# Reordering the recurrent-branch, merge and output-projection phases of the layer schedule so that they overlap

A Trainium2 kernel in Tile, reviewed for correctness before it was run.

## The reference

~~~python
import math
import jax, jax.numpy as jnp
from jax import lax
import numpy as np
D_MODEL = 1024
BATCH = 1
SEQ = 512
DEPTH = 2
CTX_LEN = 256
GRID_W = 64
EPS = 1e-6
BRANCH_W = 512
N_BRANCH = 3
CONV_K = 4
DK_A = 128
H_A = BRANCH_W // DK_A
W_A = H_A * DK_A
CHUNK = 64
W_B = BRANCH_W
NB_B = 8
BW_B = W_B // NB_B
RGLRU_C = 8.0
DH_C = 128
H_C = BRANCH_W // DH_C
W_C = H_C * DH_C
WIN_R = 8
WIN_C = 16
QCB = 16
KCB = 32
ROPE_BASE = 10000.0
SPLIT_SIZES = (3 * W_A, W_A, 2 * H_A, 2 * H_A, W_B, W_B, 3 * W_C, W_C, N_BRANCH * D_MODEL)
N_IN = sum(SPLIT_SIZES)
kernel_name = "hybrid_gdn_rglru_natten_prefix_trunk"
def rms_norm(x, g):
    xf = x.astype(jnp.float32)
    y = xf * lax.rsqrt(jnp.mean(xf * xf, axis=-1, keepdims=True) + EPS)
    return (y * g.astype(jnp.float32)).astype(x.dtype)
def l2_normalize(x):
    xf = x.astype(jnp.float32)
    return (xf * lax.rsqrt(jnp.sum(xf * xf, axis=-1, keepdims=True) + EPS)).astype(x.dtype)
def same(t):
    return t
def flip_seq(t):
    return jnp.flip(t, axis=1)
def conv_centred(x, w):
    k = w.shape[0]
    return lax.conv_general_dilated(
        x, w[:, None, :], window_strides=(1,), padding=[(k // 2, k - 1 - k // 2)],
        dimension_numbers=("NWC", "WIO", "NWC"), feature_group_count=x.shape[-1])
def axial_rope(x, rows, cols):
    half = x.shape[-1] // 2
    quarter = half // 2
    inv_freq = ROPE_BASE ** (-jnp.arange(quarter, dtype=jnp.float32) / quarter)
    def rotate(xa, pos):
        ang = pos.astype(jnp.float32)[:, None] * inv_freq
        cos = jnp.cos(ang)[None, :, None, :].astype(x.dtype)
        sin = jnp.sin(ang)[None, :, None, :].astype(x.dtype)
        x1, x2 = xa[..., :quarter], xa[..., quarter:]
        return jnp.concatenate([x1 * cos - x2 * sin, x2 * cos + x1 * sin], axis=-1)
    return jnp.concatenate([rotate(x[..., :half], rows), rotate(x[..., half:], cols)], axis=-1)
def gated_delta_rule(q, k, v, g, beta, s0):
    out_dtype = v.dtype
    bsz, length, heads, dk = q.shape
    dv = v.shape[-1]
    n = length // CHUNK
    f32 = jnp.float32
    def blocks(t):
        t = t.astype(f32).reshape(bsz, n, CHUNK, heads, *t.shape[3:])
        return jnp.moveaxis(t, (1, 3), (0, 2))
    qb, kb, vb, gb, bb = blocks(q), blocks(k), blocks(v), blocks(g), blocks(beta)
    gc = jnp.cumsum(gb, axis=-1)
    idx = jnp.arange(CHUNK)
    incl = idx[:, None] >= idx[None, :]
    strict = idx[:, None] > idx[None, :]
    diff = gc[..., :, None] - gc[..., None, :]
    decay = jnp.where(incl, jnp.exp(jnp.where(incl, diff, 0.0)), 0.0)
    k_beta = kb * bb[..., None]
    a_mat = jnp.where(strict, jnp.einsum("nbhid,nbhjd->nbhij", k_beta, kb) * decay, 0.0)
    lhs = a_mat + jnp.eye(CHUNK, dtype=f32)
    rhs = jnp.concatenate([vb * bb[..., None], k_beta * jnp.exp(gc)[..., None]], axis=-1)
    sol = lax.linalg.triangular_solve(lhs, rhs, left_side=True, lower=True, unit_diagonal=True)
    w_v, w_k = sol[..., :dv], sol[..., dv:]
    qk = jnp.einsum("nbhid,nbhjd->nbhij", qb, kb) * decay
    q_dec = qb * jnp.exp(gc)[..., None]
    k_tail = kb * jnp.exp(gc[..., -1:] - gc)[..., None]
    g_tail = jnp.exp(gc[..., -1])
    def step(s, xs):
        wv, wk, qk_c, qd, kt, gt = xs
        u = wv - jnp.einsum("bhik,bhkv->bhiv", wk, s)
        o = jnp.einsum("bhik,bhkv->bhiv", qd, s) + jnp.einsum("bhij,bhjv->bhiv", qk_c, u)
        s = s * gt[..., None, None] + jnp.einsum("bhik,bhiv->bhkv", kt, u)
        return s, o
    s_final, o = lax.scan(step, s0.astype(f32), (w_v, w_k, qk, q_dec, k_tail, g_tail))
    o = jnp.moveaxis(o, (0, 2), (1, 3)).reshape(bsz, length, heads, dv)
    return o.astype(out_dtype), s_final
def gdn_bidirectional(lat, ctx):
    ql, kl, vl, gl, bl = lat
    qc, kc, vc, gc, bc = ctx
    s0 = jnp.zeros((ql.shape[0], H_A, DK_A, DK_A), jnp.float32)
    outs_lat, outs_ctx = [], []
    for d in range(2):
        f = flip_seq if d == 1 else same
        oc, sc = gated_delta_rule(f(qc), f(kc), f(vc), f(gc[:, :, d]), f(bc[:, :, d]), s0)
        ol, _ = gated_delta_rule(f(ql), f(kl), f(vl), f(gl[:, :, d]), f(bl[:, :, d]), sc)
        outs_lat.append(f(ol))
        outs_ctx.append(f(oc))
    return outs_lat[0] + outs_lat[1], outs_ctx[0] + outs_ctx[1]
def block_diag_linear(x, w, b):
    xb = x.reshape(*x.shape[:-1], NB_B, BW_B)
    return jnp.einsum("blnd,nde->blne", xb, w).reshape(x.shape) + b
def rglru(x, wa, ba, wx, bx, lam, h0):
    xf = x.astype(jnp.float32)
    r = jax.nn.sigmoid(block_diag_linear(xf, wa, ba))
    i = jax.nn.sigmoid(block_diag_linear(xf, wx, bx))
    log_a = -RGLRU_C * r * jax.nn.softplus(-lam.astype(jnp.float32))
    a = jnp.exp(log_a)
    b = jnp.sqrt(-jnp.expm1(2.0 * log_a)) * (i * xf)
    b = b.at[:, 0].add(a[:, 0] * h0)
    def combine(lhs, rhs):
        a1, b1 = lhs
        a2, b2 = rhs
        return a1 * a2, a2 * b1 + b2
    _, h = lax.associative_scan(combine, (a, b), axis=1)
    return h
def rglru_bidirectional(x_lat, x_ctx, wa, ba, wx, bx, lam):
    h0 = jnp.zeros((x_lat.shape[0], W_B), jnp.float32)
    outs_lat, outs_ctx = [], []
    for d in range(2):
        f = flip_seq if d == 1 else same
        h_ctx = rglru(f(x_ctx), wa[d], ba[d], wx[d], bx[d], lam[d], h0)
        h_lat = rglru(f(x_lat), wa[d], ba[d], wx[d], bx[d], lam[d], h_ctx[:, -1])
        outs_lat.append(f(h_lat))
        outs_ctx.append(f(h_ctx))
    return outs_lat[0] + outs_lat[1], outs_ctx[0] + outs_ctx[1]
def neighbourhood_attention(q, k, v, k_ctx, v_ctx, rpb):
    bsz, s_len, heads, dh = q.shape
    rows = s_len // GRID_W
    wr = min(WIN_R, rows)
    ncb = GRID_W // QCB
    scale = dh ** -0.5
    q_cols = np.arange(GRID_W).reshape(ncb, QCB)
    kc_idx = np.clip(np.arange(ncb) * QCB - WIN_C // 2, 0, GRID_W - KCB)[:, None] + np.arange(KCB)
    win_c0 = np.clip(q_cols - WIN_C // 2, 0, GRID_W - WIN_C)
    col_ok = (kc_idx[:, None, :] >= win_c0[..., None]) & (kc_idx[:, None, :] < win_c0[..., None] + WIN_C)
    dc = np.clip(kc_idx[:, None, :] - q_cols[..., None], -(WIN_C - 1), WIN_C - 1) + WIN_C - 1
    rpb_cols = rpb[:, :, dc].astype(jnp.float32)
    qg = jnp.moveaxis(q.reshape(bsz, rows, ncb, QCB, heads, dh), 1, 0)
    kg = k.reshape(bsz, rows, GRID_W, heads, dh)
    vg = v.reshape(bsz, rows, GRID_W, heads, dh)
    n_loc = wr * KCB
    def row_block(args):
        r, qr = args
        r0 = jnp.clip(r - WIN_R // 2, 0, rows - wr)
        kr = lax.dynamic_slice_in_dim(kg, r0, wr, axis=1)[:, :, kc_idx]
        vr = lax.dynamic_slice_in_dim(vg, r0, wr, axis=1)[:, :, kc_idx]
        s_loc = jnp.einsum("bnqhd,bwnkhd->bhnqwk", qr, kr).astype(jnp.float32) * scale
        dr = r0 + jnp.arange(wr) - r + WIN_R - 1
        bias = jnp.transpose(jnp.take(rpb_cols, dr, axis=1), (0, 2, 3, 1, 4))
        s_loc = jnp.where(col_ok[:, :, None, :], s_loc + bias, -jnp.inf)
        s_loc = s_loc.reshape(bsz, heads, ncb, QCB, n_loc)
        s_ctx = jnp.einsum("bnqhd,bchd->bhnqc", qr, k_ctx).astype(jnp.float32) * scale
        p = jax.nn.softmax(jnp.concatenate([s_loc, s_ctx], axis=-1), axis=-1).astype(v.dtype)
        p_loc = p[..., :n_loc].reshape(bsz, heads, ncb, QCB, wr, KCB)
        return (jnp.einsum("bhnqwk,bwnkhd->bnqhd", p_loc, vr)
                + jnp.einsum("bhnqc,bchd->bnqhd", p[..., n_loc:], v_ctx))
    o = lax.map(row_block, (jnp.arange(rows), qg))
    return jnp.moveaxis(o, 0, 1).reshape(bsz, s_len, heads, dh)
def context_attention(q, k, v):
    s = jnp.einsum("bqhd,bkhd->bhqk", q, k).astype(jnp.float32) * (q.shape[-1] ** -0.5)
    p = jax.nn.softmax(s, axis=-1).astype(v.dtype)
    return jnp.einsum("bhqk,bkhd->bqhd", p, v)
def hybrid_mixer(h_lat, h_ctx, rows_idx, cols_idx, w_in, conv_a, a_log, dt_bias, onorm_a,
                 conv_b, conv_b_bias, lru_wa, lru_ba, lru_wx, lru_bx, lru_lam, rpb,
                 w_branch, w_out, with_ctx_out):
    split_at = tuple(int(i) for i in np.cumsum(SPLIT_SIZES)[:-1])
    p_lat = jnp.split(h_lat @ w_in, split_at, axis=-1)
    p_ctx = jnp.split(h_ctx @ w_in, split_at, axis=-1)
    def gdn_inputs(p, rotate):
        qkv, beta_logit, alpha_logit = p[0], p[2], p[3]
        bsz, length, _ = qkv.shape
        qkv = jax.nn.silu(conv_centred(qkv, conv_a)).reshape(bsz, length, 3, H_A, DK_A)
        q, k, v = l2_normalize(qkv[:, :, 0]), l2_normalize(qkv[:, :, 1]), qkv[:, :, 2]
        if rotate:
            q, k = axial_rope(q, rows_idx, cols_idx), axial_rope(k, rows_idx, cols_idx)
        beta = jax.nn.sigmoid(beta_logit).reshape(bsz, length, 2, H_A)
        g = -jnp.exp(a_log) * jax.nn.softplus(alpha_logit.reshape(bsz, length, 2, H_A) + dt_bias)
        return q * DK_A ** -0.5, k, v, g, beta
    def gdn_out(o, gate):
        bsz, length = o.shape[:2]
        return rms_norm(o, onorm_a).reshape(bsz, length, W_A) * jax.nn.silu(gate)
    oa_lat, oa_ctx = gdn_bidirectional(gdn_inputs(p_lat, True), gdn_inputs(p_ctx, False))
    hb_lat, hb_ctx = rglru_bidirectional(conv_centred(p_lat[4], conv_b) + conv_b_bias,
                                         conv_centred(p_ctx[4], conv_b) + conv_b_bias,
                                         lru_wa, lru_ba, lru_wx, lru_bx, lru_lam)
    def lru_out(h, gate):
        return h.astype(gate.dtype) * jax.nn.silu(gate)
    def split_heads(t):
        bsz, length, _ = t.shape
        return t.reshape(bsz, length, 3, H_C, DH_C)
    qkv_lat, qkv_ctx = split_heads(p_lat[6]), split_heads(p_ctx[6])
    oc_lat = neighbourhood_attention(qkv_lat[:, :, 0], qkv_lat[:, :, 1], qkv_lat[:, :, 2],
                                     qkv_ctx[:, :, 1], qkv_ctx[:, :, 2], rpb)
    def attn_out(o, gate):
        bsz, length = o.shape[:2]
        return o.reshape(bsz, length, W_C) * jax.nn.silu(gate)
    def merge(ya, yb, yc, gate_logits):
        gates = jax.nn.sigmoid(gate_logits.reshape(*gate_logits.shape[:-1], N_BRANCH, D_MODEL))
        merged = (gates[..., 0, :] * (ya @ w_branch[0])
                  + gates[..., 1, :] * (yb @ w_branch[1])
                  + gates[..., 2, :] * (yc @ w_branch[2]))
        return merged @ w_out
    y_lat = merge(gdn_out(oa_lat, p_lat[1]), lru_out(hb_lat, p_lat[5]),
                  attn_out(oc_lat, p_lat[7]), p_lat[8])
    if not with_ctx_out:
        return y_lat, None
    oc_ctx = context_attention(qkv_ctx[:, :, 0], qkv_ctx[:, :, 1], qkv_ctx[:, :, 2])
    y_ctx = merge(gdn_out(oa_ctx, p_ctx[1]), lru_out(hb_ctx, p_ctx[5]),
                  attn_out(oc_ctx, p_ctx[7]), p_ctx[8])
    return y_lat, y_ctx
def setup_inputs(seed: int = 0) -> dict:
    key = jax.random.key(seed)
    ks = jax.random.split(key, 24)
    f32 = jnp.float32
    def nrm(k, shape, s):
        return jax.random.normal(k, shape, f32) * s
    dt = jnp.exp(jax.random.uniform(ks[11], (DEPTH, 2, H_A), f32, math.log(1e-3), math.log(1e-1)))
    lam_a = jax.random.uniform(ks[19], (DEPTH, 2, W_B), f32, 0.9, 0.999) ** (1.0 / RGLRU_C)
    return {
        "x": nrm(ks[0], (BATCH, SEQ, D_MODEL), 1.0),
        "c": nrm(ks[1], (BATCH, D_MODEL), 1.0),
        "ctx": nrm(ks[2], (BATCH, CTX_LEN, D_MODEL), 1.0),
        "c_ctx": nrm(ks[3], (D_MODEL,), 1.0),
        "w_mod": nrm(ks[4], (DEPTH, D_MODEL, 3 * D_MODEL), 0.5 * D_MODEL ** -0.5),
        "b_mod": nrm(ks[5], (DEPTH, 3 * D_MODEL), 0.02),
        "g_pre": 1.0 + nrm(ks[6], (DEPTH, D_MODEL), 0.02),
        "g_post": 1.0 + nrm(ks[7], (DEPTH, D_MODEL), 0.02),
        "w_in": nrm(ks[8], (DEPTH, D_MODEL, N_IN), D_MODEL ** -0.5),
        "conv_a": nrm(ks[9], (DEPTH, CONV_K, 3 * W_A), CONV_K ** -0.5),
        "a_log": jnp.log(jax.random.uniform(ks[10], (DEPTH, 2, H_A), f32, 1.0, 16.0)),
        "dt_bias": dt + jnp.log(-jnp.expm1(-dt)),
        "onorm_a": 1.0 + nrm(ks[12], (DEPTH, DK_A), 0.02),
        "conv_b": nrm(ks[13], (DEPTH, CONV_K, W_B), CONV_K ** -0.5),
        "conv_b_bias": nrm(ks[14], (DEPTH, W_B), 0.02),
        "lru_wa": nrm(ks[15], (DEPTH, 2, NB_B, BW_B, BW_B), BW_B ** -0.5),
        "lru_ba": nrm(ks[16], (DEPTH, 2, W_B), 0.02),
        "lru_wx": nrm(ks[17], (DEPTH, 2, NB_B, BW_B, BW_B), BW_B ** -0.5),
        "lru_bx": nrm(ks[18], (DEPTH, 2, W_B), 0.02),
        "lru_lam": jnp.log(lam_a) - jnp.log1p(-lam_a),
        "rpb": nrm(ks[20], (DEPTH, H_C, 2 * WIN_R - 1, 2 * WIN_C - 1), 0.02),
        "w_branch": nrm(ks[21], (DEPTH, N_BRANCH, BRANCH_W, D_MODEL), BRANCH_W ** -0.5),
        "w_out": nrm(ks[22], (DEPTH, D_MODEL, D_MODEL), D_MODEL ** -0.5),
    }
def reference(x, c, ctx, c_ctx, w_mod, b_mod, g_pre, g_post, w_in, conv_a, a_log, dt_bias,
              onorm_a, conv_b, conv_b_bias, lru_wa, lru_ba, lru_wx, lru_bx, lru_lam, rpb,
              w_branch, w_out):
    s_len = x.shape[1]
    pos = jnp.arange(s_len)
    rows_idx, cols_idx = pos // GRID_W, pos % GRID_W
    silu_c = jax.nn.silu(c)
    silu_cc = jax.nn.silu(c_ctx)
    for l in range(DEPTH):
        last = l == DEPTH - 1
        shift_l, scale_l, gate_l = jnp.split(silu_c @ w_mod[l] + b_mod[l], 3, axis=-1)
        shift_c, scale_c, gate_c = jnp.split(silu_cc @ w_mod[l] + b_mod[l], 3, axis=-1)
        h_lat = rms_norm(x, g_pre[l]) * (1.0 + scale_l[:, None]) + shift_l[:, None]
        h_ctx = rms_norm(ctx, g_pre[l]) * (1.0 + scale_c) + shift_c
        y_lat, y_ctx = hybrid_mixer(h_lat, h_ctx, rows_idx, cols_idx, w_in[l], conv_a[l], a_log[l],
                                    dt_bias[l], onorm_a[l], conv_b[l], conv_b_bias[l], lru_wa[l],
                                    lru_ba[l], lru_wx[l], lru_bx[l], lru_lam[l], rpb[l],
                                    w_branch[l], w_out[l], not last)
        x = x + gate_l[:, None] * rms_norm(y_lat, g_post[l])
        if not last:
            ctx = ctx + gate_c * rms_norm(y_ctx, g_post[l])
    return x
_drawn_inputs = setup_inputs
def setup_inputs(seed=0):
    import zlib
    import numpy as np
    out = dict(_drawn_inputs(seed))
    spreads = {}
    factors = {'g_pre': 5.693,
     'g_post': 6.897,
     'a_log': 2.768,
     'onorm_a': 8.0,
     'lru_ba': 8.0,
     'lru_bx': 8.0,
     'rpb': 34.112}
    for name, (base, spread) in spreads.items():
        noise = np.random.default_rng([zlib.crc32(name.encode()), seed]).standard_normal(out[name].shape)
        drawn = base * np.exp(spread * noise) if base else spread * noise
        out[name] = __import__('jax').numpy.asarray(drawn.astype(out[name].dtype))
    for name, factor in factors.items():
        out[name] = (out[name] * factor).astype(out[name].dtype)
    return out
~~~

## The kernel before

This version passed the check below.

Parts that the change does not touch are left out, as marked.

~~~python
import math
from contextlib import ExitStack
import numpy as np
import concourse.bass as bass
import concourse.tile as tile
from concourse import mybir
F32 = mybir.dt.float32
F16 = mybir.dt.float16
F32R = mybir.dt.float32r
I32 = mybir.dt.int32
AF = mybir.ActivationFunctionType
OP = mybir.AluOpType
PSUM = bass.MemoryType.PSUM
P = 128
D = 1024
KD = D // P
SEQ = 512
CTX = 256
NT = SEQ + CTX
LT = SEQ // P
TT = NT // P
DEPTH = 2
EPS = 1e-6
NH = 4
GAP = 2
FETCH = 2.0
ORDERED = {mybir.EngineType.PE, mybir.EngineType.DVE, mybir.EngineType.Activation, mybir.EngineType.Pool}
LAT = 0.2
SLACK = -0.2
FINE = ("k", "q", "v", "g")
SH = 16.0
SW = 128.0
UN = 1.0 / (SH * SW)
ORDER_F = (4, 5, 0, 1, 2, 3)
ORDER_R = (5, 4, 3, 2, 1, 0)
NEG = -1.0e30
RGLRU_C = 8.0
ATT = 1.0 / math.sqrt(128.0)
# ... lines 39 to 41 left out
class Flow:
    def __init__(self):
        self.now, self.tasks = 0.0, []
        self.free, self.ready, self.used, self.near = {}, {}, {}, {}
        self.banks, self.kept, self.wire, self.ring = [None] * 5, set(), 0.0, []
        self.spent, self.touch, self.sp, self.pool = set(), {}, 0.0, []
    def spawn(self, gen, rank, delay=0.0):
        t = Task(gen, rank, self.now + delay)
        self.tasks.append(t)
        return t
    def run(self):
        while self.tasks:
            best = None
            for t in self.tasks:
                if t.gate is not None:
                    if not t.gate():
                        continue
                    t.gate, t.at = None, max(t.at, self.now)
                key = (0, t.rank, t.at) if t.at <= self.now else (1, t.at, t.rank)
                if best is None or key < best[0]:
                    best = (key, t)
            t = best[1]
            self.now = max(self.now, t.at)
            try:
                w = next(t.gen)
# ... lines 67 to 72 left out
            else:
                t.at = self.now + max(w, 0.0)
    def note(self, eng, op, args, kw):
        aps = [x for x in list(args) + list(kw.values()) if isinstance(x, bass.AP)]
        ins = aps[1:]
        n = max(math.prod(x.shape[1:]) for x in aps)
        start = max([self.free.get(eng, 0.0)] + [self.ready.get(x.name, 0.0)
                                                  - (LAT / 2 if self.near.get(x.name) == eng else 0.0) for x in ins])
        for x in ins:
            if x.space == PSUM and self.touch.get(x.name, (eng,))[0] != eng:
                start = max(start, self.touch[x.name][1] + LAT)
        if eng == "act":
            us = (n / 1200.0 + 0.09 + 0.09 * sum(isinstance(kw.get(x), bass.AP) for x in ("scale", "bias"))
                  + 0.2 * (kw.get("accum_out") is not None) + 0.1 * (AF.Identity in args))
        elif op == "tensor_tensor_scan":
            us = n / 480.0 + 0.11
        elif eng == "pool":
            us = (n / 510.0 + 0.1 if n < 512 else n / 375.0) if op == "tensor_tensor" else n / 1000.0 + 0.12
        else:
            fast = (op == "tensor_scalar" and all(x.space == aps[0].space for x in ins)
                    or all(x.dtype == F16 for x in aps))
            us = n / (1920.0 if fast else 960.0) + 0.07 + 0.06 * sum(x.shape[1:] == (1,) for x in ins)
        if eng == "dve" and sum(x.space != PSUM for x in ins if x.shape[1:] != (1,)) > 1:
            us += 0.35 * any(a < start + us and b > start for a, b in self.pool)
        end = self.free[eng] = start + us
        self.last = (start, us)
        if eng == "pool" and us > 0.25:
            self.pool = self.pool[-20:] + [(start, end)]
        for x in ins:
# ... lines 102 to 104 left out
        for x in (aps[0], kw.get("accum_out")):
            if x is not None:
                self.ready[x.name] = end + LAT
                self.near[x.name] = eng
    def sooner(self, n, src):
        r = self.ready.get(src.name, 0.0)
        return (max(self.free.get("dve", 0.0), r) + n / 960.0 + 0.07
                < max(self.free.get("act", 0.0), r) + n / 1200.0 + 0.09)
    def fetched(self, dst, ring=False):
        at = max(self.now, self.sp)
        if ring:
            i = self.ring.index(dst.name)
# ... lines 117 to 123 left out
    def freed(self, *names):
        for n in names:
            if n not in self.spent:
                yield lambda: n in self.spent
            yield self.used.get(n, 0.0) - self.now
    def product(self, dst, us):
        self.now += us
        self.ready[dst.name] = self.now + LAT
        self.near[dst.name] = "pe"
    def until(self, *tiles, slack=SLACK):
        return max(self.ready.get(t.name, 0.0) for t in tiles) - self.now - slack
    def bank_free(self, i):
        t = self.banks[i]
        if t is None:
            return 0.0
        return 1e9 if t in self.kept else self.used.get(t, self.now + 1.5)
    def room(self, n=1):
        while True:
            d = sorted(self.bank_free(i) for i in range(len(self.banks)))[n - 1] - self.now
            if d <= 0:
                return
# ... lines 145 to 153 left out
class Engine:
    def __init__(self, flow, name, eng):
        self.flow, self.name, self.eng = flow, name, eng
    def __getattr__(self, op):
# ... lines 158 to 161 left out
        return call
def ended(*tasks):
    return lambda: all(t.done for t in tasks)
def schedule(l):
# ... lines 166 to 168 left out
    kqv = [[(w, hd) for w in "kqv"] for hd in range(NH)]
    za = [("za", i) for i in range(NH)]
    s = [a0[0], z[0], a0[1], z[1], a0[2], z[2], a0[3], z[3], a0[4], kqv[0][0], a0[5]]
    s += kqv[0][1:] + kqv[1] + kqv[2]
    s += [a1[0], kqv[3][0], a1[1], kqv[3][1], a1[2], kqv[3][2], a1[3], za[0], a1[4], za[1], a1[5], ("merge",)]
    s += [("g", 2, m) for m in range(KD)] + [za[2], za[3], ("lru",)]
    for j in range(4):
        s += [("xb", j), ("zb", j)]
    s += [("g", 0, m) for m in range(KD)] + [("out",)] + [("g", 1, m) for m in range(KD)]
    return s
def chunk_of(t):
    if t[0] == "a":
        return {"q": 0, "k": 4, "v": 8}[t[2]] + 2 * t[1] + t[3]
    if t[0] == "g":
        return 40 + 8 * t[1] + t[2]
    return {"za": 12, "xb": 16, "zb": 20, "q": 24, "k": 28, "v": 32, "z": 36}[t[0]] + t[1]
def build(tc, A, out):
    nc = tc.nc
    es = ExitStack()
    fl = Flow()
    V, S, G = (Engine(fl, n, e) for n, e in (("dve", nc.vector), ("act", nc.scalar), ("pool", nc.gpsimd)))
    def pool(name, bufs=1, space=None):
        kw = {"space": space} if space is not None else {}
        return es.enter_context(tc.tile_pool(name=name, bufs=bufs, **kw))
    cons = pool("cons")
    lay = pool("lay", 2)
    wp = pool("wp", 2)
    hp = pool("hp")
    yp = pool("yp", 2)
    small = pool("small", 3)
    plat = pool("plat", 2, PSUM)
# ... lines 200 to 214 left out
    def lat_t(name):
        t = plat.tile([P, SEQ], F32, tag="lat", name=name)
        lats.append(t.name)
        return t
    def ctx_t(name):
        t = pctx.tile([P, CTX], F32, tag="ctx", name=name + "c")
# ... lines 221 to 224 left out
    def pst(name, shape, dt=F32, keep=False):
        t = pot.tile(shape, dt, tag="ot", name=name)
        fl.hold(t, keep)
        return t
    ident = cons.tile([P, P], F32, name="ident")
    cc = cons.tile([P, KD, 2], F32, name="cc")
    sel4 = cons.tile([P, 4], F32, name="sel4")
# ... lines 232 to 235 left out
    ident16 = cons.tile([P, P], F16, name="ident16")
    C = {}
    def raw_t(shape, name):
        t = wp.tile(shape, F32, tag="raw", name=name, bufs=3)
        fl.ring.append(t.name)
        return t
    def load_consts():
        for name, shape, dt in (("cos", [P, LT, P], F32), ("sin", [P, LT, P], F32), ("lm", [P, 2, 2, P], F16),
                                ("lmc", [P, 5, 2, 64], F16), ("bd", [P, P], F16)):
            C[name] = cons.tile(shape, dt, name=name)
            nc.sync.dma_start(C[name], A[name])
        t = raw_t([P, 5, P], "tri")
        nc.sync.dma_start(t, A["tri"])
        C["tri"] = cons.tile([P, 5, P], F32R, name="trir")
# ... lines 250 to 254 left out
    def const_t(name, shape, v, dt=F32):
        t = cons.tile(shape, dt, name=name)
# ... lines 257 to 261 left out
    def rsqrt(dst, v, n, tag):
        yg = small.tile([P, 2, n], F32, tag=tag + "y", name=tag + "y")
        t = small.tile([P, n], F32, tag=tag + "t", name=tag + "t")
# ... lines 265 to 273 left out
    def softplus(dst, z, n, tag):
        w = small.tile([P, n], F32, tag=tag + "w", name=tag + "w", bufs=1)
        s = small.tile([P, n], F32, tag=tag + "s", name=tag + "s", bufs=1)
        q = small.tile([P, n], F32, tag=tag + "q", name=tag + "q", bufs=1)
        p = small.tile([P, n], F32, tag=tag + "p", name=tag + "p", bufs=1)
# ... lines 279 to 292 left out
    class Weights:
# ... lines 294 to 308 left out
        def split(self, pool_=None):
            if self.raw:
# ... lines 311 to 313 left out
                kw = {"bufs": 3 if pool_.name == "n0" else 1} if pool_ else {}
                if self.more is not None and not pool_:
                    self.n += 1
                    if self.n % 2:
                        pool_ = self.more
                        kw = {"bufs": 2}
                hi = (pool_ or wp).tile([P, nk, P], F16, tag="whi", name=f"whi_{key[1]}", **kw)
                lo = (pool_ or wp).tile([P, nk, P], F16, tag="wlo", name=f"wlo_{key[1]}", **kw)
# ... lines 322 to 332 left out
        def take(self, key):
            yield lambda: self.pair and self.pair[0][3]
            hi, lo, k, _ = self.pair.pop(0)
            assert k == key, (k, key)
# ... lines 337 to 344 left out
        def widen(self, pool_):
            self.more = pool_
            if pool_ is not None:
                self.ahead()
    W = Weights()
    def seg(dst, off, w, ks, nk, xs, a, b, ahead=False):
        hi, lo = w
        for k in ks:
            for part in range(2):
                mm(dst[:, a - off:b - off], hi[:, k, :], xs(part, k, a, b), start=(k == 0 and part == 0), stop=False)
                yield 0.0
            if ahead and k == 0:
                W.ahead()
        yield fl.until(lo)
# ... lines 359 to 378 left out
    sc = cons.tile([P, KD, 32], F32, name="sc")
# ... lines 380 to 399 left out
    def mod_tiles(l, out_):
        out_["cond"] = lay.tile([P, KD, 3], F32, tag="cond", name=f"cond{l}")
        nc.sync.dma_start(out_["cond"], A["cond"][l])
        out_["sa"] = lay.tile([P, KD, 2], F32, tag="sa", name=f"sa{l}")
        out_["sb"] = lay.tile([P, KD, 2], F32, tag="sb", name=f"sb{l}")
    def mod_cols(l, out_, row, k0, n):
# ... lines 406 to 410 left out
        t = small.tile([P, 4, 2, 2], F32, tag="modt", name="modt", bufs=1)[:, :n]
# ... lines 412 to 433 left out
    def gate_rows(l, pp, wp_, out_, rowt):
        row = rowt()
        nc.sync.dma_start(row, A["b_gate"][l])
        def fin(pm):
            V.tensor_tensor(row, pm, row, OP.add)
            fl.drop(pm)
            gg = pp.tile([P, 2, D], F32, name="gg")
# ... lines 441 to 457 left out
        def load(l, part, i):
            t = wp_.tile([P, 2, 2, 256], F32, tag="wm", name="wm", bufs=2)
# ... lines 460 to 463 left out
    def tile_rstd(ss, dst, scale, tag):
        v = small.tile([P, 1], F32, tag=tag + "v", name=tag + "v")
        V.scalar_tensor_tensor(v, ss, scale, eps_t, op0=OP.mult, op1=OP.add)
        rsqrt(dst, v, 1, tag)
    def normed(pp, xt, there):
        jk = pp.tile([P, 512], F16, tag="jk", name="jk")
        ss = small.tile([P, 2], F32, tag="nss", name="nss")
# ... lines 471 to 475 left out
        r = small.tile([P, 1], F32, tag="nr", name="nr")
        tile_rstd(ss[:, 0:1], r, 1.0 / D, "n")
        sq = pp.tile([P, D], F32, tag="xo", name="sq", bufs=6)
# ... lines 479 to 483 left out
    def startup(mod, firsts):
        with tc.tile_pool(name="n0", bufs=1) as pp:
            xT = pp.tile([P, KD, NT], F32, name="xT")
            h = st["h"] = hp.tile([P, 2, KD, NT], F16, tag="h", name="h0")
            xts, raws = {}, {}
            def fetch_x(ts):
                for t in ts:
                    xts[t] = pp.tile([P, D], F32, tag="xt", name="xt", bufs=TT)
                    nc.sync.dma_start(xts[t], A["xin"][t * P:(t + 1) * P, :])
                    fl.fetched(xts[t])
            def fetch_mod(q):
                for k in range(0, KD, 2):
                    raw = raws[q, k] = pp.tile([P, 2, 2, 256], F32, tag="wm", name="wm", bufs=12)
# ... lines 497 to 516 left out
            th = small.tile([P, KD, 2], F32, tag="modt", name="th", bufs=1)
# ... lines 518 to 524 left out
            def tiles_(ts, vec):
                ss = pp.tile([P, 2, 2], F32, tag="xss", name="xss", bufs=3)
                r = pp.tile([P, 2], F32, tag="xr", name="xr", bufs=3)
                for n in range(2):
                    for i, t in enumerate(ts):
                        yield fl.until(xts[t])
                        jk = pp.tile([P, 512], F16, tag="jk", name="jk", bufs=2)
# ... lines 532 to 552 left out
            def quarter(q, before):
# ... lines 554 to 565 left out
                row = pp.tile([P, 256], F32, tag="row", name="row", bufs=2)
# ... lines 567 to 612 left out
    lam = cons.tile([P, DEPTH, 8], F32, name="lam")
    rate = cons.tile([P, 2 * DEPTH, 8], F32, name="rate")
# ... lines 615 to 627 left out
    def layer(l, mod, first):
# ... lines 629 to 645 left out
        def conv_in(pp, o, nm, bufs):
            b = pp.tile([P, NT + 8], F32, tag="cbuf", name="cb" + nm, bufs=bufs)
# ... lines 648 to 655 left out
        def conv4(pp, b, n, wt, j, bias, nm, bufs):
            c = pp.tile([P, NT + 8], F32, tag="cout", name="co" + nm, bufs=bufs)
# ... lines 658 to 664 left out
        def ld(name, shape, src_ap, dt=F32, bufs=2):
            t = lay.tile(shape, dt, tag=name, name=f"{name}{l}", bufs=bufs)
# ... lines 667 to 679 left out
        wah = lay.tile([P, KD, 16], F16, tag="wah", name=f"wah{l}", bufs=1)
        wal = lay.tile([P, KD, 16], F16, tag="wal", name=f"wal{l}", bufs=1)
        gst = lay.tile([P, 2, TT, 2, NH], F32R, tag="gst", name=f"gst{l}")
        egc = lay.tile([P, 2, 2, TT, NH], F32, tag="egc", name=f"egc{l}")
        bst = lay.tile([P, TT, 2, NH], F32, tag="bst", name=f"bst{l}")
        def decays():
# ... lines 686 to 698 left out
            bet = small.tile([P, TT, 8], F32, tag="bet", name="bet", bufs=1)
            S.activation(bet, pab[:, :, 0:8], AF.Exp, scale=-UN)
            zal = small.tile([P, TT, 8], F32, tag="zal", name="zal", bufs=1)
# ... lines 702 to 705 left out
            gal = small.tile([P, TT, 8], F32, tag="gal", name="gal", bufs=1)
# ... lines 707 to 711 left out
            gh = small.tile([P, TT, 8], F32R, tag="gh", name="gh", bufs=1)
# ... lines 713 to 729 left out
        def load_lw(j):
            t = rp.tile([P, 4, P], F32, tag="lw", name="lw", bufs=2)
# ... lines 732 to 734 left out
        def rg_core(pp, yb, j, lwr, b, before):
            xb = yield from conv4(pp, b, NT + GAP, cvb, j, cvbb[:, j:j + 1], "b", 3)
            yield lambda: sum(xfree) == j
            xh = pp.tile([P, NT + GAP], F16, tag="xh", name="xh")
            xl = pp.tile([P, NT + GAP], F16, tag="xl", name="xl")
            S.activation(xh, xb[:, :NT + GAP], AF.Copy)
            yield fl.until(xh)
            V.tensor_tensor(xl, xb[:, :NT + GAP], xh, OP.subtract)
            yield fl.until(lwr)
            lw = [pp.tile([P, 4, P], F16, tag=f"lw{i}", name=f"lw{i}", bufs=2) for i in range(2)]
# ... lines 745 to 749 left out
            aa = pp.tile([P, 2, NT], F32, tag="aa", name="aa")
            zz = pp.tile([P, 2, NT], F32, tag="zz", name="zz")
            ix = pp.tile([P, 2, NT], F32, tag="ix", name="ix")
            xsegs = ((0, SEQ, 0), (SEQ, NT, SEQ + GAP))
            for d in range(2):
                tr = pp.tile([P, NT], F32, tag="tr", name="tr")
                ti = pp.tile([P, NT], F32, tag="ti", name="ti")
# ... lines 757 to 771 left out
                for a, b, xo in xsegs:
                    V.scalar_tensor_tensor(ix[:, d, a:b], ti[:, a:b], 1.0, xb[:, xo:xo + b - a],
                                           op0=OP.add, op1=OP.mult)
                S.activation(tr, tr, AF.Tanh, scale=cpos[:, ci:ci + 1], bias=cpos[:, ci:ci + 1])
# ... lines 776 to 785 left out
            for d in range(2):
                hh = pp.tile([P, NT], F32, tag=("tr", "ti")[d], name="hh")
# ... lines 788 to 798 left out
                yield fl.until(hh)
            z = zview(yb, j)
            yield lambda: ("zb", j) in gates and gates["zb", j].done
            G.tensor_tensor(hs[0][:, :ntok], hs[0][:, :ntok], hs[1][:, :ntok], OP.add)
            yield fl.until(hs[0])
            V.tensor_tensor(hs[0][:, :ntok], hs[0][:, :ntok], z[:, :ntok], OP.mult)
            yield fl.until(hs[0])
            yield from put_y(yb, j, hs[0], 0.5 * UN)
            yield fl.until(yb)
        xfree = []
        BLK = (0, 8, 24, 32)
        NAT = "p (r n c) -> p r n c"
        ROWS, COLS = "p (r g c) -> p r g c", "p (g r c) -> p r g c"
        attn_bias, biases, tables = [], [], [(hd, i) for hd in range(NH) for i in range(3)]
        def load_bias(pp):
            if tables:
                hd, i = tables.pop(0)
                t = pp.tile([P, 512], F32, tag="bias", name="bias", bufs=2)
# ... lines 817 to 819 left out
        def attn_block(pp, hd, n, q, kk, vt, y32, z):
# ... lines 821 to 831 left out
            pr = pp.tile([P, 512], F32, tag="pr", name="pr", bufs=2)
            sm = small.tile([P, 4], F32, tag="st", name="st")
# ... lines 834 to 847 left out
            ptt = pp.tile([P, 4, P], F32, tag="ptt", name="ptt", bufs=2)
# ... lines 849 to 856 left out
        def attn_ctx(pp, q, kk, vt, y32, z):
# ... lines 858 to 861 left out
            sm = small.tile([P, 8], F32, tag="st2", name="st2")
# ... lines 863 to 865 left out
            pr = pp.tile([P, 2, 256], F32, tag="pr", name="pr", bufs=2)
# ... lines 867 to 880 left out
            ptt = pp.tile([P, 2, 256], F32, tag="ptt", name="ptt", bufs=2)
# ... lines 882 to 888 left out
        def attn_core(pp, yc, hd, q, kk, vv, before):
            yield before
            yield fl.until(vv)
            vt = pp.tile([P, 10, P], F32, tag="vt", name="vt")
# ... lines 893 to 900 left out
            y32 = pp.tile([P, ntok], F32, tag="y32", name="y32")
            z = zview(yc, hd)
            yield ended(gates["z", hd])
            blocks = []
            for n in range(4 if last else 5):
                if n > 1:
                    yield ended(blocks[n - 2])
                blocks.append(fl.spawn(attn_block(pp, hd, n, q, kk, vt, y32, z) if n < 4 else
                                       attn_ctx(pp, q, kk, vt, y32, z), 4))
                yield 0.5
            yield ended(*blocks)
            yield fl.until(y32)
            yield from put_y(yc, hd, y32, 0.5 * UN)
            yield fl.until(yc)
        def merge_in(mp, mg, br, m, o, t, first_, final, before):
# ... lines 916 to 923 left out
            if final:
                yield fl.until(t)
                pair = mg[:, m, :].bitcast(F16)
                S.activation(pair[:, :ntok], t[:, :ntok], AF.Copy, scale=0.5 / SW)
                yield fl.until(mg)
                V.scalar_tensor_tensor(pair[:, ntok:], t[:, :ntok], 0.5 / SW, pair[:, :ntok],
                                       op0=OP.mult, op1=OP.subtract)
        HALF = [P, 2, P]
        cbufs = []
        def tok(t_):
            return slice(t_ * P, (t_ + 1) * P)
        def at(t_):
            return lambda u: t_[:, u, :]
        HALVES = (slice(0, 64), slice(64, P))
# ... lines 938 to 944 left out
        def gdn_prep(gp, which, hl, b, half, state, before):
# ... lines 946 to 973 left out
            ss = small.tile([P, TT], F32, tag="lss", name="lss")
            r = small.tile([P, TT], F32, tag="lr", name="lr")
            tmp = gp.tile([P, LT, P], F32, tag="gm0", name="rope")
            sw = "p t (g two q) -> p (t g) two q"
            for i in (1, 0):
                for t in range(i * cut, (i + 1) * cut):
                    jk = small.tile([P, P], F16, tag="jk", name="jk", bufs=1)
# ... lines 981 to 1011 left out
        def gdn_half(gp, hh):
            half = {"hh": hh, "preps": [], "reads": []}
            for n in ("qT", "kT"):
                half[n] = gp.tile([P, 2, ntok if n == "qT" else NT], F32, tag=n, name=n)
            for n in ("kt", "vt"):
                half[n] = gp.tile([P, 2, TT, P], F32, tag=n, name=n)
            half["oa"] = gp.tile([P, 2, LT if last else TT, P], F32, tag="oa", name="oa", bufs=2)
# ... lines 1019 to 1032 left out
        def gdn_chunks(gp, half):
            oa = half["oa"]
            no = LT if last else TT
            ss = small.tile([P, 2, TT], F32, tag="oss", name="oss")
# ... lines 1037 to 1042 left out
            def finish():
                yield ended(*chains)
                for t in half["qks"]:
                    cbufs.remove(t.name)
                r = small.tile([P, 2, TT], F32, tag="orr", name="orr")
# ... lines 1048 to 1054 left out
        def gdn_direction(gp, half, d):
# ... lines 1056 to 1063 left out
            def gtile(tag, bufs=1, dt=F32):
                return gp.tile(HALF, dt, tag=f"{tag}{d}", name=tag, bufs=bufs)
            def want(s):
                return not (last and s < 2)
            def pre():
                yield ended(dcy, *preps[:4])
                for s in range(TT):
                    if s > 1:
# ... lines 1072 to 1091 left out
                    if fresh:
                        if len(half["kk"]) >= 4:
                            yield lambda: half["used"] >= len(half["kk"]) - 3
                        if want(s):
# ... lines 1096 to 1098 left out
                            yield lambda: (i < len(half["qks"]) or
                                           len(cbufs) < 2 and (i == 0 or len(half["preps"]) == 6))
                        yield from fl.room(2)
                        pkk = mm2("pkk", kx, kx)
# ... lines 1103 to 1114 left out
                    if fresh:
                        kk = half["kk"][t_] = gp.tile(HALF, F32, tag="kks", name="kks", bufs=4)
                        S.activation(kk, pkk, AF.Copy)
                        if want(s):
                            if i == len(half["qks"]):
                                half["qks"].append(gp.tile([P, 3, 2, P], F32, tag="cbuf", name="qks", bufs=2))
# ... lines 1121 to 1141 left out
            def inverse(e):
                def gtile(tag, bufs=1, dt=F16, shape=HALF):
                    return gp.tile(shape, dt, tag=f"{tag}{d}{e}", name=tag, bufs=bufs)
# ... lines 1145 to 1147 left out
                for s in range(e, TT, lanes):
                    yield lambda: done["pre"] > s
                    lh, ll = aheads[s][3:5]
                    Y = gtile("Y", 2)
# ... lines 1152 to 1159 left out
                    X = gtile("X", shape=[P, 2, 2, 64])
                    for hs_ in HALVES:
                        copy(X[hs_], px[hs_, :, None, hs_].to_broadcast([64, 2, 2, 64]))
                    for n in range(5):
# ... lines 1164 to 1171 left out
                        if n < 4:
                            X = gtile("X", shape=[P, 2, 2, 64])
# ... lines 1174 to 1177 left out
                            Y = diag[1]
                            for hs_ in HALVES:
                                copy(Y[hs_, :, hs_], py[hs_, :, hs_])
                        else:
                            X = diag[0]
# ... lines 1183 to 1187 left out
                            Y = gtile("Y", 2)
# ... lines 1189 to 1196 left out
                    X = gtile("X")
                    copy(X, px)
                    py = mm2("py", at(ip), at(Y))
                    Y = gtile("Y", 2)
# ... lines 1201 to 1214 left out
            def add(t_, p, col=None):
                first_ = t_ not in half["oa_set"]
                half["oa_set"].add(t_)
                half["left"][t_] -= 1
                if col is None:
                    if first_:
                        S.activation(oa[:, :, t_, :], p, AF.Copy)
# ... lines 1222 to 1231 left out
                if half["left"][t_] == 0:
                    yield fl.until(oa)
                    for u in range(2):
                        jk = small.tile([P, P], F16, tag="jk", name="jk", bufs=1)
                        S.activation(jk, oa[:, u, t_, :], AF.Square, accum_out=half["ss"][:, u, t_:t_ + 1])
            def chain():
                yield ended(*preps)
                state = None
                for s in range(TT):
                    yield lambda: done["pre"] > s
                    t_ = order[s]
                    ktl, pT, bb = aheads[s][:3]
                    if state is not None:
                        eg = lambda u: egc[:, 0, d, s, 2 * hh + u:2 * hh + u + 1]
                        yield fl.until(state)
# ... lines 1247 to 1261 left out
                    uu = gtile("uu")
                    if state is None:
                        pu = mm2("pu", at(Yf), lambda u: vt[:, u, t_, :])
                        V.tensor_tensor(uu, pu, bb, OP.mult)
# ... lines 1266 to 1269 left out
                    if s < TT - 1:
                        yield from fl.room()
                        pS = mm2("pS", at(ktl), at(uu))
                        ns = gtile("S", 2)
                        if state is None:
                            V.tensor_copy(ns, pS)
                        else:
# ... lines 1277 to 1291 left out
        def gdn_out(mp, half, ya, u, before):
            yield before
            hd, oa = 2 * half["hh"] + u, half["oa"]
            yield ended(half["task"])
            yield lambda: ("za", hd) in gates and gates["za", hd].done
            z = zview(ya, hd)
            y32 = mp.tile([P, NT], F32, tag="y32", name="y32")
# ... lines 1299 to 1308 left out
        def out_weights(pp, out_):
            wo = out_["wo"] = pp.tile([P, 2, KD, D], F16, name="wo")
# ... lines 1311 to 1324 left out
            for k in range(KD):
                out_.setdefault("puts", []).append(fl.spawn(put(k, nxt_), 7))
                if k < KD - 1:
                    nxt_ = load(k + 1)
                    yield
        def out_tail(pp, t, py, xt, gg, h, nmod, before):
            jk = pp.tile([P, 512], F16, tag="jk", name="jk")
            ss = small.tile([P, 2], F32, tag="nss", name="nss")
# ... lines 1333 to 1337 left out
            r = small.tile([P, 1], F32, tag="nr", name="nr")
            tile_rstd(ss[:, 0:1], r, 1.0 / D, "n")
            yield lambda: len(turned) >= t - 2
            xo = pp.tile([P, D], F32, tag="xo", name="xo", bufs=6)
            halves = []
            for hf in range(2):
# ... lines 1344 to 1346 left out
                V.tensor_tensor(xo[:, cols], xo[:, cols], xt[:, cols], OP.add)
                halves.append(fl.free["dve"])
                if last:
                    nc.sync.dma_start(out[t * P:(t + 1) * P, cols], xo[:, cols])
# ... lines 1351 to 1368 left out
            for q in range(2):
                yield fl.until(pts[q])
                hxs.append(pp.tile([P, 4, P], F32, tag="hx", name="hx", bufs=3))
# ... lines 1372 to 1381 left out
        def out_tiles(pp, mg, wo, gg, nmod):
            tails, order = {}, range(LT if last else TT)
            h = None if last else hp.tile([P, 2, KD, NT], F16, tag="h", name=f"h{l + 1}")
            for i, t in enumerate(order):
# ... lines 1386 to 1391 left out
                    yield from fl.freed(*lats[-2:])
                    py = [lat_t(f"py{hf}") for hf in range(2)]
                xt = pp.tile([P, D], F32, tag="xt", name="xt", bufs=2)
                nc.sync.dma_start(xt, st["src"][t * P:(t + 1) * P, :])
                for hfs in ((0,), (1,)) if last and t == LT - 1 else ((0, 1),):
                    for k in range(KD):
                        pair = mg[:, k, :].bitcast(F16)
                        for n, (part, wi) in enumerate(((0, 0), (0, 1), (1, 0))):
                            lhs = pair[:, part * ntok + t * P:part * ntok + (t + 1) * P]
                            for hf in hfs:
                                mm(py[hf], lhs, wo[:, wi, k, hf * 512:(hf + 1) * 512],
                                   start=(k == 0 and n == 0), stop=(k == KD - 1 and n == 2))
                        yield 0.0
                tails[t] = fl.spawn(out_tail(pp, t, py, xt, gg, h, nmod, list(tails.values())), 1)
            return h, tails
        nxt, read, turned = {}, set(), []
        with ExitStack() as layer_:
            gps, ats, rgs, sps = (ExitStack() for _ in range(4))
            gp = gps.enter_context(tc.tile_pool(name=f"gd{l}", bufs=1, side="right", reuse_waits="tile"))
            ap = ats.enter_context(tc.tile_pool(name=f"at{l}", bufs=1, reuse_waits="tile"))
            dcy = fl.spawn(decays(), 1)
            halves = [gdn_half(gp, 0), None]
            yc = yp.tile([P, 4, 2, NT], F16, tag="y", name=f"yc{l}")
            ya = yb = mp = mg = rp = op = None
            core = lambda: True
            side = iter(())
            outs, qk, gates, sums = [], {}, {}, {}
            opening, need = False, None
            for tkn in schedule(l):
                kind = tkn[0]
                if kind == "merge":
                    yield core
                    ats.close()
                    mp = layer_.enter_context(tc.tile_pool(name=f"mg{l}", bufs=1, reuse_waits="tile"))
                    mg = mp.tile([P, KD, ntok], F32, name="mg")
                    rowt = lambda: mp.tile([P, NT], F32, tag="y32", name="row")[:, :512]
                    outs = []
                    for half in halves:
                        for u in range(2):
                            outs.append(fl.spawn(gdn_out(mp, half, ya, u, ended(*outs)), 4))
                    side = iter(()) if last else modulation(l + 1, nxt, (0, 1), wload, rowt)
                    continue
                if kind == "lru":
                    opening = True
                    continue
                if kind == "out":
                    for need in side:
                        if need is not None:
                            yield fl.until(need)
                    need = None
                    yield core
                    rgs.close()
                    op = layer_.enter_context(tc.tile_pool(name=f"op{l}", bufs=1, side="right", reuse_waits="tile"))
                    side = out_weights(op, nxt)
                    continue
                if kind == "za" and ya is None:
                    ya = yp.tile([P, 4, 2, NT], F16, tag="y", name=f"ya{l}")
                if kind == "g":
                    if need is not None:
                        yield fl.until(need)
                    need = next(side, None)
                if kind == "xb" and tkn[1]:
                    lwr = load_lw(tkn[1])
                if kind in ("xb", "zb") and rp is not None:
                    if need is not None:
                        yield fl.until(need)
                    need = next(side, None)
                wide = kind in ("k", "v", "xb") or (kind == "a" and tkn[2] != "q") or not last
                o = first.pop(0) if first else (yield from proj(KD, hx, wide, "_".join(map(str, (l,) + tkn)),
                                                                (l,) + tkn))
                if opening:
                    opening = False
                    yield ended(*outs)
                    gps.close()
                    ggp = layer_.enter_context(tc.tile_pool(name=f"gg{l}", bufs=1, side="right", reuse_waits="tile"))
                    sp = sps.enter_context(tc.tile_pool(name=f"sp{l}", bufs=1, reuse_waits="tile"))
                    layer_.callback(sps.close)
                    W.widen(sp)
                    rp = rgs.enter_context(tc.tile_pool(name=f"rg{l}", bufs=1, side="right", reuse_waits="tile"))
                    yb = yp.tile([P, 4, 2, NT], F16, tag="y", name=f"yb{l}")
                    side = gate_rows(l, ggp, rp, nxt, rowt)
                if kind == "a":
                    if halves[tkn[1]] is None:
                        yield ended(*halves[0]["chains"])
                        halves[1] = gdn_half(gp, 1)
                    yield from gdn_front(gp, halves[tkn[1]], tkn[2], tkn[3], o)
                elif kind in ("z", "za", "zb"):
                    gates[tkn] = fl.spawn(silu_gate(o, {"z": yc, "za": ya, "zb": yb}[kind], tkn[1]), 6)
                elif kind == "k":
                    if tkn[1] == 0:
                        load_bias(ap)
                        load_bias(ap)
                    qk["k"] = ap.tile([P, NT], F32, tag="kk", name="kk", bufs=2)
# ... lines 1485 to 1488 left out
                elif kind == "q":
                    yield core
                    q = qk["q"] = ap.tile([P, ntok], F32, tag="q", name="q")
# ... lines 1492 to 1496 left out
                elif kind == "v":
                    vv = ap.tile([P, NT], F32, tag="vv", name="vv")
                    S.activation(vv[:, SEQ:], o[1], AF.Copy, scale=UN)
                    S.activation(vv[:, :SEQ].rearrange(COLS, g=8, r=8), o[0].rearrange(ROWS, g=8, r=8), AF.Copy, scale=UN)
                    fl.drop(*o)
                    core = ended(fl.spawn(attn_core(ap, yc, tkn[1], qk["q"], qk["k"], vv, core), 4))
                elif kind == "xb":
                    if tkn[1] == 0:
                        lwr = load_lw(0)
                    b = conv_in(rp, o, "b", 2)
                    core = ended(fl.spawn(rg_core(rp, yb, tkn[1], lwr, b, core), 4))
                elif kind == "g":
                    br, m = tkn[1:]
                    t = mp.tile([P, NT], F32, tag="mt", name="mt", bufs=2)
                    for p, sl in both(o):
                        S.activation(t[:, sl], p, AF.Tanh, scale=0.5 * UN)
                    fl.drop(*[p for p, _ in both(o)])
                    if need is not None:
                        yield fl.until(need)
                    need = next(side, None)
                    y = (ya, yb, yc)[br]
                    o = yield from proj(4, lambda part, k, a, b: y[:, k, part, a:b], not last, f"b{l}_{br}_{m}",
                                        (l, "b", br, m), br != 2)
                    sums[m] = fl.spawn(merge_in(mp, mg, br, m, o, t, br == 2, br == 1,
                                                ended(*([sums[m]] if m in sums else []))), 5)
                    if m == KD - 1:
                        for need in side:
                            if need is not None:
                                yield fl.until(need)
                        need = None
            if not last:
                W.ahead()
            yield ended(*sums.values(), *nxt["puts"])
            h, tails = yield from out_tiles(op, mg, nxt["wo"], nxt["gg"], nxt)
            if last:
                yield ended(*tails.values())
                return None, None
            st["h"], st["src"] = h, x1
            ws = []
# ... lines 1536 to 1540 left out
            os_ = [pair_t("f0"), (lat_t("f1"), pst("f1c", [P, CTX], keep=True))]
            yield ended(*[tails[t] for t in range(LT)])
            for o, w in zip(os_, ws):
                yield from seg(o[0], 0, w, ks, KD, hx, 0, SEQ)
# ... lines 1545 to 1547 left out
            for t in range(LT, TT):
                yield ended(tails[t])
                for o, w in zip(os_, ws):
                    yield from seg(o[1], SEQ, w, ks, KD, hx, t * P, (t + 1) * P)
                    if t == TT - 1 and w is ws[0]:
                        W.load()
                        fl.spawn(W.split(), 7)
            W.load()
        return nxt, os_
    with tc.manual_schedule(engines=ORDERED):
        fl.spawn(main(), 9)
        fl.run()
    es.close()
_N = np.arange
# ... lines 1562 to 1593 left out
def _layout(i):
    a = {k: np.asarray(v) for k, v in i.items()}
    L = DEPTH
# ... lines 1597 to 1646 left out
def kernel(**inputs):
# ... lines 1648 to 1651 left out
    for name, v in _layout(inputs).items():
        arrays[f"in_{name}"] = v
        aps[name] = nc.dram_tensor(f"in_{name}", v.shape, mybir.dt.from_np(v.dtype), kind="ExternalInput").ap()
    out = nc.dram_tensor("out_x", (SEQ, D), F32, kind="ExternalOutput").ap()
# ... lines 1656 to 1660 left out
~~~

## The change

The change keeps the tensor engine busy at three phase boundaries of each layer. The first recurrent gate projection moves ahead of the point where the delta-rule pool is closed. The switch to the output-projection pool moves two merge steps later. The first output tile no longer waits for the whole merge: it follows the merged blocks one at a time through a `merged` table. `yb` is now allocated at its first gate projection, because that comes before the recurrent pool opens.

~~~diff
--- before.py
+++ after.py
@@ -171,11 +171,13 @@
     s = [a0[0], z[0], a0[1], z[1], a0[2], z[2], a0[3], z[3], a0[4], kqv[0][0], a0[5]]
     s += kqv[0][1:] + kqv[1] + kqv[2]
     s += [a1[0], kqv[3][0], a1[1], kqv[3][1], a1[2], kqv[3][2], a1[3], za[0], a1[4], za[1], a1[5], ("merge",)]
     s += [("g", 2, m) for m in range(KD)] + [za[2], za[3], ("lru",)]
-    for j in range(4):
-        s += [("xb", j), ("zb", j)]
-    s += [("g", 0, m) for m in range(KD)] + [("out",)] + [("g", 1, m) for m in range(KD)]
+    s += [("zb", 0), ("xb", 0), ("xb", 1)]
+    for j in range(1, 4):
+        s += [("zb", j)] + [("xb", j + 1)] * (j < 3)
+    s += [("g", 0, m) for m in range(KD)] + [("g", 1, m) for m in range(2)] + [("out",)]
+    s += [("g", 1, m) for m in range(2, KD)]
     return s
 def chunk_of(t):
     if t[0] == "a":
         return {"q": 0, "k": 4, "v": 8}[t[2]] + 2 * t[1] + t[3]
@@ -927,8 +929,9 @@
                 S.activation(pair[:, :ntok], t[:, :ntok], AF.Copy, scale=0.5 / SW)
                 yield fl.until(mg)
                 V.scalar_tensor_tensor(pair[:, ntok:], t[:, :ntok], 0.5 / SW, pair[:, :ntok],
                                        op0=OP.mult, op1=OP.subtract)
+                merged[m] = fl.free["dve"] + LAT
         HALF = [P, 2, P]
         cbufs = []
         def tok(t_):
             return slice(t_ * P, (t_ + 1) * P)
@@ -1394,8 +1397,11 @@
                 xt = pp.tile([P, D], F32, tag="xt", name="xt", bufs=2)
                 nc.sync.dma_start(xt, st["src"][t * P:(t + 1) * P, :])
                 for hfs in ((0,), (1,)) if last and t == LT - 1 else ((0, 1),):
                     for k in range(KD):
+                        if i == 0:
+                            yield lambda: k in merged
+                            yield merged[k] + 0.2 - fl.now
                         pair = mg[:, k, :].bitcast(F16)
                         for n, (part, wi) in enumerate(((0, 0), (0, 1), (1, 0))):
                             lhs = pair[:, part * ntok + t * P:part * ntok + (t + 1) * P]
                             for hf in hfs:
@@ -1403,8 +1409,9 @@
                                    start=(k == 0 and n == 0), stop=(k == KD - 1 and n == 2))
                         yield 0.0
                 tails[t] = fl.spawn(out_tail(pp, t, py, xt, gg, h, nmod, list(tails.values())), 1)
             return h, tails
+        merged = {}
         nxt, read, turned = {}, set(), []
         with ExitStack() as layer_:
             gps, ats, rgs, sps = (ExitStack() for _ in range(4))
             gp = gps.enter_context(tc.tile_pool(name=f"gd{l}", bufs=1, side="right", reuse_waits="tile"))
@@ -1458,18 +1465,19 @@
                     need = next(side, None)
                 wide = kind in ("k", "v", "xb") or (kind == "a" and tkn[2] != "q") or not last
                 o = first.pop(0) if first else (yield from proj(KD, hx, wide, "_".join(map(str, (l,) + tkn)),
                                                                 (l,) + tkn))
-                if opening:
+                if kind == "zb" and yb is None:
+                    yb = yp.tile([P, 4, 2, NT], F16, tag="y", name=f"yb{l}")
+                if opening and kind == "xb":
                     opening = False
                     yield ended(*outs)
                     gps.close()
                     ggp = layer_.enter_context(tc.tile_pool(name=f"gg{l}", bufs=1, side="right", reuse_waits="tile"))
                     sp = sps.enter_context(tc.tile_pool(name=f"sp{l}", bufs=1, reuse_waits="tile"))
                     layer_.callback(sps.close)
                     W.widen(sp)
                     rp = rgs.enter_context(tc.tile_pool(name=f"rg{l}", bufs=1, side="right", reuse_waits="tile"))
-                    yb = yp.tile([P, 4, 2, NT], F16, tag="y", name=f"yb{l}")
                     side = gate_rows(l, ggp, rp, nxt, rowt)
                 if kind == "a":
                     if halves[tkn[1]] is None:
                         yield ended(*halves[0]["chains"])
@@ -1525,9 +1533,9 @@
                                 yield fl.until(need)
                         need = None
             if not last:
                 W.ahead()
-            yield ended(*sums.values(), *nxt["puts"])
+            yield ended(*nxt["puts"])
             h, tails = yield from out_tiles(op, mg, nxt["wo"], nxt["gg"], nxt)
             if last:
                 yield ended(*tails.values())
                 return None, None
~~~

## The check

The check is the build for the chip, then a run in the instruction-level simulator with its race detector on. The run must end, and the outputs must be finite and agree with the reference within bounds. The ways it can end:

A. it passes
B. a data race: two accesses to the same memory (SBUF, PSUM or DRAM) that nothing orders, a PSUM bank conflict among them
C. a semaphore race: a wait that different increments can meet, or an increment or clear that is not ordered with a wait and can change what the wait sees
D. deadlock or hang: instructions wait on each other for ever, whether the build finds the cycle, the simulator stops, or the run times out
E. NaN or inf turns up in an output or on the way
F. wrong values: finite, but they differ from the reference by more than the check allows
G. a read of memory that was never written or still holds another tile's data, or an access out of bounds
H. the build refuses the kernel: no space, an operand or instruction that the hardware rules do not allow, or a check of the builder such as low-precision accumulation
I. the chip stops the program with an error

## The review, before the run

Build order matters here. PE, DVE, ACT and Pool run in traced order, and the `Flow` tasks decide that order. Tile orders accesses as traced. A consumer traced before its producer therefore need not give a race; it can read old bytes. A slot taken before its old reader is traced can deadlock.

**Token order.** The new order is zb0, xb0, xb1, zb1, xb2, zb2, xb3, zb3, so only the first pair is swapped. All eight projections appear once. The g tokens are also complete: 8 for branch 2, 8 for branch 0, and 2+6 for branch 1. The assert in `take` holds if the weight list is built from `schedule(l)`; that code is not shown.

**Opening.** At zb0 `opening` is true but `kind == "xb"` is false, so no pool changes. `rp` is None, so `side` is not stepped. xb0 then waits `yield ended(*outs)` and opens the pools before `load_lw(0)` and `conv_in`. `load_lw(1)` comes later, so `rp` exists.

**`yb` slot.** `yp` has two slots: yc, ya, then yb in yc's slot. The last reads of yc are the branch-2 products, all traced before zb0. First writes stay in the order yc, ya, yb in both layers. Safe.

**Rings in `rp`.** cbuf has 2 slots: xb2 reuses xb0's buffer about three projections later, and `conv4` is the first step of `rg_core`. cout has 3 slots: xb3 comes about five projections after xb0, while the `ix` reads of core 0 come early in that core. xh and xl are guarded by `sum(xfree) == j`. No cycle found.

**Weight parity.** `widen` now happens with zb0 already consumed, so `self.n` may enter layer 1 with flipped parity. Two slots per pool, with roughly three tiles in flight, still fit. The depth logic is not shown, so some deadlock risk remains.

**`side` generators.** `gate_rows` is drained at g(0,7) by `if m == KD - 1`, so the two early branch-1 steps get None from `next(side, None)`. `out_weights` gets 12 steps and is then drained at g(1,7), so `nxt["puts"]` is complete.

**`merged`.** It is set after the last write to `mg[:, m]`. Every k is awaited when `i == 0`, and later tiles follow. The lambda reads the current k while its generator is suspended. A negative delay is clamped by `max(w, 0.0)`. The dict is created per layer. Dropping `sums` from the wait loses nothing else visible: the `lat` banks have `fl.freed(*lats[-2:])`, and later merges write other blocks of `mg`.

**Pool close.** `yield core` still precedes `rgs.close()`.

**Least trusted place.** Branch 1 reads `yb` through `y[:, k, part, a:b]`. Before, `yield core` at "out" stood ahead of every such read. Now g(1,0) and g(1,1) precede it, and nothing visible in the g path waits for the last `rg_core`. If core 3 were late, PE would read the silu gate's fp32 bits as fp16, or unwritten bytes.

The order then rests on model time. A layer-1 projection of 512 columns costs about 24 × 0.215 = 5.2 us, a wide one about 7.8 us, and a branch product about 2.6 us.

From the end of xb0, six projections take about 39 us. Eight branch-0 steps take about 62 us. The gate projection of g(1,0) takes another 5 us, so the first read comes near 106 us.

A core is roughly 18 to 20 us of DVE work. Four of them, partly overlapped, end near 80 to 95 us. Rank 4 puts them ahead of the rank-5 merges, and a saturated DVE also stalls PE through the PSUM banks. Layer 0 has over 40 us more slack.

The swap can bring PE up to one projection closer, which the g(1,0) gate projection itself roughly pays back. The margin looks positive but is not enforced.

**Numerics.** No arithmetic changed, and the accumulation order is the same.

Chances: A 64, B 2, C 1, D 9, E 8, F 5, G 8, H 2, I 1.
Forecast: A

## The result

The version produced NaN or inf.

~~~text
NonfiniteError: yb1_19327 has 991 nan elements, 1.51214599609375%
~~~

## The repair

A later version passed the same check. Against the failing version:

~~~diff
--- before.py
+++ after.py
@@ -1517,18 +1517,20 @@
                     br, m = tkn[1:]
                     t = mp.tile([P, NT], F32, tag="mt", name="mt", bufs=2)
                     for p, sl in both(o):
                         S.activation(t[:, sl], p, AF.Tanh, scale=0.5 * UN)
                     fl.drop(*[p for p, _ in both(o)])
                     if need is not None:
                         yield fl.until(need)
                     need = next(side, None)
                     y = (ya, yb, yc)[br]
+                    if br == 1:
+                        yield core
                     o = yield from proj(4, lambda part, k, a, b: y[:, k, part, a:b], not last, f"b{l}_{br}_{m}",
                                         (l, "b", br, m), br != 2)
                     sums[m] = fl.spawn(merge_in(mp, mg, br, m, o, t, br == 2, br == 1,
                                                 ended(*([sums[m]] if m in sums else []))), 5)
                     if m == KD - 1:
                         for need in side:
                             if need is not None:
                                 yield fl.until(need)
                         need = None
~~~

## Why

**The lines.** In `schedule`, the change puts two branch-1 steps ahead of the pool switch: `[("g", 1, m) for m in range(2)] + [("out",)]`. The wait for the recurrent branch is the `yield core` under `if kind == "out":`. Before the change, that token preceded every branch-1 step, so `core`, by then the last `rg_core`, had ended before any of them. The wait was written ahead of `rgs.close()`, yet it also ordered every read of `yb`.

Now g(1,0) and g(1,1) come first. Their path reads `yb` through `lambda part, k, a, b: y[:, k, part, a:b]`. Nothing printed on that path waits for `core`: `fl.until(need)` concerns the side generator, and the gate projection reads `hx`.

**What sits in `yb`.** A block `yb[:, j]` is first filled by `silu_gate`. `rg_core` later takes the gate as `z = zview(yb, j)`, multiplies by it and calls `put_y(yb, j, hs[0], 0.5 * UN)`. The block therefore holds the gate first and the fp16 pair afterwards. A branch-1 product traced between the two reads the gate. Tile orders accesses as traced, so it makes the later `put_y` wait for that read. There is then no race to report, because by its record the order is correct.

**The message.** 991 is 1.51214599609375% of 65536, and 65536 = 128 × 512. That is one `y[:, k, part, 0:512]` operand in layer 1, where only the 512 latent tokens remain. The name `yb1` comes from `name=f"yb{l}"`.

The fraction fits fp32 words read as fp16. Half the elements are low halves, whose bits are close to uniform. An fp16 value is NaN when its five exponent bits are all ones and its mantissa is not zero: 1/32 × 1023/1024. Half of that is 1.56%, or about 1023 of 65536, with a spread of about 32. The count of 991 is about one spread below. High halves of ordinary fp32 values give no NaN. Wholly unwritten memory would be all NaN, and the stale fp16 pairs of `yc` in the same slot should hold none.

**The repair.** `if br == 1:` with `yield core` stands between the gate projection and the branch product. At that point `core` is the last `rg_core`, since only "xb" tokens set it in this phase. That task ends after `put_y` and `yield fl.until(yb)`. All four blocks are then traced, as the old wait at "out" already relied on. This is a cure: the producer is traced before the consumer, whatever the time model says. For g(1,2) onward the wait is already met. The gate projection of g(1,0) may still overlap the recurrence.

The repaired version keeps the zb/xb swap, the earlier `yb` allocation, the `merged` table and `yield ended(*nxt["puts"])`. None of these therefore had to be undone to pass the check, though they may have shifted the timing that exposed the missing wait.

**Not settled.** The runs do not say which block `k`, which part, or which of the two early steps was read first. The bodies of `silu_gate`, `zview` and `put_y` are not printed, so the fp32 gate layout is inferred from their use and the NaN fraction. Layer 0 has the same missing order; the tool names only layer 1.

## On a chip

Yes. The wrong order is in the traced instruction streams, so on a chip TensorE would also multiply gate bits as if they were fp16 results, and `put_y` would overwrite them only afterwards. This rests on the code; the simulator reported the NaN, and a chip run is not shown.

## The review in hindsight

The review named the cause exactly: "nothing visible in the g path waits for the last `rg_core`", with PE reading "the silu gate's fp32 bits as fp16". It then forecast A and left E at 8.

The step that went wrong is "The margin looks positive but is not enforced." It rested on "A core is roughly 18 to 20 us of DVE work", on an overlap of the four cores, and on a first read "near 106 us" against an end at 80 to 95 us. The read time was counted in projections, but the core time and the overlap were not counted from lines of code, and the result shows that the combined error exceeded the gap. Estimated time was allowed to stand in for a missing wait.

The printed code showed that the other two branches do not depend on timing. Branch 2 follows the `yield core` under "merge", and branch 0 follows `yield ended(*outs)` at the opening. Branch 1 had its one printed guard under "out", and the diff moved that token behind two of its readers.

The review also noted "`yield core` still precedes `rgs.close()`" as safe. That is true of the pool, but the same line had been the only printed guard of `yb`.

## What to carry to other kernels

When a schedule token moves, list every order its waits supplied, including those for buffers the wait was not written next to. Where a framework orders accesses as traced, a consumer traced too early need not give a race report: it can read whatever the buffer holds at that point. An unguarded producer and consumer should count as a fault even when a time estimate shows a margin. A NaN share near 1.56% in an fp16 operand suggests fp32 words read as fp16, since about 1/32 of random fp16 patterns are NaN and half the elements are near-random low halves.
